# A change to a kernel

A Trainium2 kernel in Tile for eight cores. Each change is traced through the code before it is run; then its result is given, and at the end why.

## The inputs

From the reference program:

~~~python
D_MODEL = 2048
BATCH = 1
SEQ = 256
DEPTH = 2
CHUNK = 64
N_MIXERS = 2
N_LAYERS_A = (DEPTH + 1) // 2
N_LAYERS_B = DEPTH // 2
FOX_HEADS = 16
FOX_HEAD_DIM = D_MODEL // FOX_HEADS
FOX_QKV = FOX_HEADS * FOX_HEAD_DIM
FOX_IN = 3 * FOX_QKV + FOX_HEADS
FOX_Q_BLOCK = 128
FOX_FORGET_BIAS = 3.0
SWA_Q_HEADS = 32
SWA_KV_HEADS = 4
SWA_HEAD_DIM = D_MODEL // SWA_Q_HEADS
SWA_Q = SWA_Q_HEADS * SWA_HEAD_DIM
SWA_KV = SWA_KV_HEADS * SWA_HEAD_DIM
SWA_IN = SWA_Q + 2 * SWA_KV
SWA_WINDOW = 128
SWA_WIN_CHUNKS = SWA_WINDOW // CHUNK
ROPE_THETA = 10000.0
D_FF = 11 * D_MODEL // 4
CONV_WIDTH = 3
EPS = 1e-6
kernel_name = "fox_swa_sink_convglu_hybrid"
_drawn_inputs = setup_float32
def setup_float32(seed: int = 0) -> dict:
    key = jax.random.key(0)
    ks = jax.random.split(key, 17)
    def normal(k, shape, scale):
        return jax.random.normal(k, shape, jnp.float32) * scale
    out_scale = (2 * DEPTH) ** -0.5
    return {
        "x": normal(ks[0], (BATCH, SEQ, D_MODEL), 1.0),
        "attn_norm": 1.0 + normal(ks[1], (DEPTH, D_MODEL), 0.1),
        "ffn_norm": 1.0 + normal(ks[2], (DEPTH, D_MODEL), 0.1),
        "fox_w_in": normal(ks[3], (N_LAYERS_A, D_MODEL, FOX_IN), D_MODEL ** -0.5),
        "fox_f_bias": FOX_FORGET_BIAS + normal(ks[4], (N_LAYERS_A, FOX_HEADS), 0.5),
        "fox_q_norm": 1.0 + normal(ks[5], (N_LAYERS_A, FOX_HEAD_DIM), 0.1),
        "fox_k_norm": 1.0 + normal(ks[6], (N_LAYERS_A, FOX_HEAD_DIM), 0.1),
        "fox_w_out": normal(ks[7], (N_LAYERS_A, FOX_QKV, D_MODEL), FOX_QKV ** -0.5 * out_scale),
        "swa_w_in": normal(ks[8], (N_LAYERS_B, D_MODEL, SWA_IN), D_MODEL ** -0.5),
        "swa_q_norm": 1.0 + normal(ks[9], (N_LAYERS_B, SWA_HEAD_DIM), 0.1),
        "swa_k_norm": 1.0 + normal(ks[10], (N_LAYERS_B, SWA_HEAD_DIM), 0.1),
        "swa_sinks": normal(ks[11], (N_LAYERS_B, SWA_Q_HEADS), 0.5),
        "swa_w_out": normal(ks[12], (N_LAYERS_B, SWA_Q, D_MODEL), SWA_Q ** -0.5 * out_scale),
        "ffn_w_up": normal(ks[13], (DEPTH, D_MODEL, 2 * D_FF), D_MODEL ** -0.5),
        "ffn_conv_w": normal(ks[14], (DEPTH, CONV_WIDTH, D_FF), CONV_WIDTH ** -0.5),
        "ffn_conv_b": normal(ks[15], (DEPTH, D_FF), 0.02),
        "ffn_w_down": normal(ks[16], (DEPTH, D_FF, D_MODEL), D_FF ** -0.5 * out_scale),
    }
def setup_float32(seed=0):
    import zlib
    import numpy as np
    out = dict(_drawn_inputs(seed))
    spreads = {}
    factors = {'fox_q_norm': 3.259,
     'fox_k_norm': 3.726,
     'swa_q_norm': 7.133,
     'swa_k_norm': 7.045,
     'swa_sinks': 8.0,
     'ffn_conv_b': 6.973}
    for name, (base, spread) in spreads.items():
        noise = np.random.default_rng([zlib.crc32(name.encode()), seed]).standard_normal(out[name].shape)
        drawn = base * np.exp(spread * noise) if base else spread * noise
        out[name] = __import__('jax').numpy.asarray(drawn.astype(out[name].dtype))
    for name, factor in factors.items():
        out[name] = (out[name] * factor).astype(out[name].dtype)
    return out
def setup_inputs():
    return {k: jnp.asarray(v).astype(jnp.bfloat16) for k, v in setup_float32(0).items()}
~~~

## The kernel

This version passes the check below. Parts that the changes do not touch are left out, as marked.

~~~python
import numpy as np
import ml_dtypes
from concourse import mybir, bass
BF = mybir.dt.bfloat16
F16 = mybir.dt.float16
F32 = mybir.dt.float32
ACT = mybir.ActivationFunctionType
ALU = mybir.AluOpType
AX = mybir.AxisListType
EPS = 1e-6
D = 2048
NEG = -1e30
# ... lines 13 to 21 left out
def _consts():
    bf = ml_dtypes.bfloat16
    ident = np.eye(128, dtype=np.float32)
# ... lines 25 to 34 left out
    cb = np.concatenate([ident, trineg, negones, causal, swa_a, swa_b], axis=1).astype(bf)
# ... lines 36 to 42 left out
def kernel(tc, ins, outs):
# ... lines 44 to 46 left out
    cb_d = nc.inline_tensor(cb_np, name="cbf")
    cf_d = nc.inline_tensor(cf_np, name="cf32")
    groups = [list(range(8))]
    pid = nc.sync.partition_id()
    pidg = nc.gpsimd.partition_id()
    with (
        tc.sbuf_pool(name="w", bufs=1) as wp,
        tc.sbuf_pool(name="b", bufs=1) as bp,
        tc.sbuf_pool(name="t", bufs=2) as tp,
        tc.psum_pool(name="mm", bufs=5) as mmp,
        tc.psum_pool(name="sm", bufs=3) as smp,
    ):
        def scoped(label):
# ... lines 60 to 69 stand in the diff
            return smp.tile(shape, dt, name=name, tag="sm")
        o_dst = [bp.tile([128, 8, 256], BF, name=f"odst{h}") for h in range(2)]
        x_dst = [bp.tile([128, 8, 256], BF, name=f"xdst{h}") for h in range(2)]
        ag = [[bp.tile([128, 8, 256], BF, name=f"ag{h}{p}") for p in range(3)] for h in range(2)]
        s_dst = [bp.tile([128, 8, 1], F32, name=f"sdst{i}") for i in range(6)]
        shared = [t[:] for t in o_dst + x_dst + ag[0] + ag[1] + s_dst]
        cb = bp.tile([128, 896], BF, name="cb")
        ident16 = bp.tile([128, 128], F16, name="ident16")
        cf = bp.tile([128, 128], F32, name="cf")
        ident = cb[:, 0:128]
        trineg2 = cb[:, 128:384]
        trineg = cb[:, 128:256]
        causal = cb[:, 384:512]
# ... lines 83 to 89 stand in the diff
        sinkb = bp.tile([128, 4], BF, name="sinkb")
        gb = bp.tile([128, 2, 64], BF, name="gb")
        xown = bp.tile([128, 2, 256], BF, name="xown", tag="xtok0")
        ctab = bp.tile([128, 256], F32, name="ctab", tag="xtok1")
        wchain = []
        def wdma(o, i, gate=True):
            d = nc.sync.dma_start(out=o, in_=i)
            if gate and len(wchain) >= 2:
                tc.add_manual_dep(
                    d.ins, wchain[-2].ins.name,
                    mybir.DependencyInfo(mybir.DependencyClass.Sync, mybir.DependencyReason.DATA),
# ... lines 101 to 116 stand in the diff
            g.dma_start(out=xown[:], in_=ins["x"][0, :, bass.ds(pidg * 256, 256)].rearrange("(h p) f -> p h f", p=128))
            g.dma_start(out=cf[:], in_=cf_d[:, 0:128])
            g.dma_start(out=sinkb[:], in_=ins["swa_sinks"][0, bass.ds(pidg * 4, 4)].partition_broadcast(128))
            g.dma_start(out=gb[:, 0, :], in_=ins["swa_q_norm"][0, :].partition_broadcast(128))
            g.dma_start(out=gb[:, 1, :], in_=ins["swa_k_norm"][0, :].partition_broadcast(128))
            g.dma_start(out=ctab[:], in_=cf_d[:, 128:384])
        wfox = wp.tile([128, 16, 770], BF, name="wfox", tag="r1")
        fw = ins["fox_w_in"]
        for c in range(2):
            ks = slice(c * 8, c * 8 + 8)
# ... lines 127 to 133 stand in the diff
        wu = [[None] * 3 for _ in range(2)]
        wd = [None, None]
        def load_up(l):
            t0 = wp.tile([128, 16, 512], BF, name=f"wua{l}")
            t1 = wp.tile([128, 16, 512], BF, name="wub", tag="wub")
            t2 = wp.tile([128, 16, 448], BF, name="wuc", tag="wuc")
            def ld(t, o, col, n):
                for kk in range(2):
                    wdma(t[:, kk * 8:kk * 8 + 8, o:o + n], ins["ffn_w_up"][l, kk * 1024:(kk + 1) * 1024, bass.ds(pid * 704 + col, n)].rearrange("(k p) f -> p k f", p=128))
            ld(t0, 0, 0, 256)
# ... lines 144 to 151 stand in the diff
            for c, (j, ch) in enumerate(((0, 0), (1, 8), (2, 16), (3, 28), (4, 36))):
                wdma(wd[l][:, ch:ch + 8, :], src[j * 128:(j + 1) * 128])
                if j == 2:
                    s4 = src[640:704].rearrange("q (a b) f -> q a b f", b=2)
                    for b in range(2):
                        wdma(wd[l][64 * b:64 * b + 64, 24:28, :], s4[:, :, b, :])
        gconv = bp.tile([128, 6, 258], BF, name="gconv")
        nc.vector.memset(gconv[:, :, 0:2], 0.0)
        nc.vector.tensor_copy(ident16[:], ident)
        ones = bp.tile([128, 1], BF, name="ones")
        nc.vector.memset(ones[:], 1.0)
        mhalf = bp.tile([128, 8], F32, name="mhalf")
        nc.vector.memset(mhalf[:], -0.5)
        kz = [bp.tile([128, 2, 128], F16, name=f"kz{h}") for h in range(2)]
        vz = [bp.tile([128, 2, 128], BF, name=f"vz{h}") for h in range(2)]
        for h in range(2):
# ... lines 168 to 178 stand in the diff
            for t in range(6):
                n = 128 if t < 5 else 64
                nc.tensor.transpose(ps[0:n, t, :], crow[:, t * 128:t * 128 + n], ident[0:8, 0:8])
            nc.vector.tensor_copy(cprm[:, 0:5, :], ps[:, 0:5, :])
            nc.vector.tensor_copy(cprm[0:64, 5, :], ps[0:64, 5, :])
        def cw(l, j, t):
            return cprm[:, t, l * 3 + j:l * 3 + j + 1]
        def cbias(l, t):
            return cprm[:, t, 6 + l:7 + l]
        xT = wp.tile([128, 16, 256], F16, name="xT", tag="r3")
        @scoped('prep_x')
        def prep_x(h):
            hs = slice(h * 128, h * 128 + 128)
            xn = ag[h][1][:].rearrange("p r f -> p (r f)").bitcast(F16)
            ss = tp.tile([128, 1], F32, name="ssx")
            nc.scalar.activation(xn, xraw[h], ACT.Square, scale=float(D) ** -0.5, accum_out=ss[:])
            vx = tp.tile([128, 1], F32, name="vx0")
# ... lines 196 to 215 stand in the diff
            for h in range(2):
                for m in range(2):
                    nc.tensor.transpose(ps[:, m, h * 128:h * 128 + 128], xown[:, h, m * 128:m * 128 + 128], ident)
            nc.vector.tensor_copy(xres[:], ps[:])
        kT = bp.tile([128, 2, 256], F16, name="kT")
# ... lines 221 to 236 stand in the diff
            nk = 128 * (h + 1)
            ssq = tp.tile([128, 4], F32, name="ssq")
            junk = tp.tile([128, 128], BF, name="junkq")
            for i in range(4):
                nc.scalar.activation(junk[:], pq[:, i * 128:(i + 1) * 128], ACT.Square, accum_out=ssq[:, i:i + 1])
            vq = tp.tile([128, 4], F32, name="vq")
# ... lines 243 to 266 stand in the diff
            S = sm([128, 2, nk], name="S")
            for i in range(2):
                nc.tensor.matmul(S[:, i, :], lhsT=qT[:, i, :], rhs=kT[:, i, 0:nk], start=True, stop=False)
                for p in range(2):
                    if h == 1:
# ... lines 272 to 277 stand in the diff
            den = tp.tile([128, 2], F32, name="den")
            for i in range(2):
                nc.scalar.activation(P[:, i, :], S[:, i, :], ACT.Exp, bias=nm[:, i:i + 1], accum_out=den[:, i:i + 1])
            rden = tp.tile([128, 2], F32, name="rden")
            nc.vector.reciprocal(rden[:], den[:])
            for i in range(2):
                nc.vector.tensor_scalar(P[:, i, :], P[:, i, :], rden[:, i:i + 1], None, ALU.mult)
            nt = h + 1
            pp = sm([128, 2, nt, 128], F16, name="pp")
# ... lines 287 to 298 stand in the diff
        kzT = bp.tile([128, 2, 256], F16, name="kzT")
        T1 = [bp.tile([128, 5, 64], F16, name=f"T1{h}") for h in range(2)]
        T2 = [bp.tile([128, 5, 64], F16, name=f"T2{h}") for h in range(2)]
        def prep_swa():
            nc.vector.tensor_scalar(nsink[:], sinkb[:], -1.0, None, ALU.mult)
            nc.vector.tensor_scalar(gb[:, 0, :], gb[:, 0, :], 0.125, None, ALU.mult)
            for h in range(2):
                for T, c in ((T1, 0), (T2, 1)):
                    tab = ctab[:, (h * 2 + c) * 64:(h * 2 + c + 1) * 64]
                    nc.vector.tensor_tensor(T[h][:, 0:4, :], tab.unsqueeze(1).to_broadcast([128, 4, 64]), gb[:, 0, :].unsqueeze(1).to_broadcast([128, 4, 64]), ALU.mult)
                    nc.vector.tensor_tensor(T[h][:, 4, :], tab, gb[:, 1, :], ALU.mult)
        @scoped('swa_in')
        def swa_in(h, w):
            ps = mm([128, 384], name="psw")
            xd = x_dst[h][:].rearrange("p r f -> p (r f)")
# ... lines 314 to 319 stand in the diff
            nk = 128 * (h + 1)
            nt = h + 1
            sq = tp.tile([128, 320], BF, name="sq", tag="sq", bufs=1)
            nc.scalar.activation(sq[:], ps[:, 0:320], ACT.Square)
            ssq = tp.tile([128, 5], F32, name="ssq5")
            nc.vector.tensor_reduce(ssq[:], sq[:].rearrange("p (a b) -> p a b", b=64), AX.X, ALU.add)
            evx = tp.tile([128, 1], F32, name="evx")
            nc.vector.tensor_scalar(evx[:], vx, EPS, None, ALU.mult)
            vq = tp.tile([128, 5], F32, name="vq5")
            nc.vector.tensor_scalar(vq[:], ssq[:], 1.0 / 64, evx[:], ALU.mult, ALU.add)
# ... lines 330 to 334 left out
            m1 = tp.tile([128, 5, 64], F32, name="m1", tag="m1", bufs=1)
            m2 = tp.tile([128, 5, 64], F32, name="m2", tag="m2", bufs=1)
            nc.vector.tensor_tensor(m1[:], p3, T1[h][:], ALU.mult)
            nc.vector.tensor_tensor(m2[:], p3, T2[h][:], ALU.mult)
            qr = tp.tile([128, 5, 64], F16, name="qr", tag="qr", bufs=1)
            nc.vector.tensor_tensor(qr[:, :, 0:32], m1[:, :, 0:32], m2[:, :, 32:64], ALU.subtract)
            nc.vector.tensor_tensor(qr[:, :, 32:64], m1[:, :, 32:64], m2[:, :, 0:32], ALU.add)
            for i in range(2):
                nc.vector.tensor_scalar(kz[h][:, i, i * 64:i * 64 + 64], qr[:, 4, :], rq[:, 4:5], None, ALU.mult)
            pt = sm([128, 4, 128], F16, name="pts")
# ... lines 345 to 353 stand in the diff
                S = sm([128, 2, nk], name="Ssw")
                for i in range(2):
                    nc.tensor.matmul(S[:, i, :], lhsT=qT[:, pr, :], rhs=kzT[:, i, 0:nk], start=True, stop=False)
# ... lines 357 to 362 stand in the diff
            es = tp.tile([128, 4], F32, name="es")
            nc.vector.tensor_tensor(es[:], nm[:], nsink[:], ALU.subtract)
            nc.scalar.activation(es[:], es[:], ACT.Exp)
            P = tp.tile([128, 4, nk], F16, name="Psw", tag="P", bufs=1)
            den = tp.tile([128, 4], F32, name="den4")
            for i in range(4):
                nc.scalar.activation(P[:, i, :], Ss[i // 2][:, i % 2, :], ACT.Exp, bias=nm[:, i:i + 1], scale=rq[:, i:i + 1], accum_out=den[:, i:i + 1])
            nc.vector.tensor_tensor(den[:], den[:], es[:], ALU.add)
            rden = tp.tile([128, 4], F32, name="rden4")
            nc.vector.reciprocal(rden[:], den[:])
            for i in range(4):
                nc.vector.tensor_scalar(P[:, i, :], P[:, i, :], rden[:, i:i + 1], None, ALU.mult)
            pp = sm([128, 4, nt, 128], F16, name="pps")
# ... lines 376 to 381 stand in the diff
            po = sm([128, 2, 128], name="pos")
            for pr in range(2):
                n = 0
                for i in range(2):
# ... lines 386 to 391 stand in the diff
        @scoped('out_proj')
        def out_proj(h, w):
            hs = slice(h * 128, h * 128 + 128)
            ps = mm([128, 2, 128], name="pso")
            od = o_dst[h][:].rearrange("p r f -> p (r f)")
            for m in range(2):
# ... lines 398 to 416 stand in the diff
            rx = tp.tile([128, 1], F32, name="rx")
            nc.gpsimd.tensor_tensor(rx[:], vx[:], mhalf[:, 0:1], ALU.pow)
            return vx, rx
        @scoped('bcast_r')
        def bcast_r(rx):
# ... lines 422 to 464 stand in the diff
                for i in range(4 if half else 8):
                    yield p, (2 * i if half else i), q * 128, c0 + i
# ... lines 467 to 490 stand in the diff
            xtok[h] = bp.tile([128, 256], F32, name=f"xtok{h}", tag=f"xtok{h}")
            ps = sm([128, 2, 128], name="pxt")
# ... lines 493 to 498 stand in the diff
                s = sems.pop()
                n = cc.remote_dma_broadcast_einops(dst[:], src, remote_sem=s, repeat="R p f -> S p R f")
# ... lines 501 to 572 stand in the diff
~~~

## The check

Each version is built for the chip and then run in the instruction-level simulator with its race detector on. The run must end, and the outputs must be finite and agree with the reference within bounds. A version can fail by a data race, a semaphore race, a deadlock, NaN or inf, wrong values, a read of memory that it has not written, or a refusal by the build. The simulator fills memory that was never written with NaN and refuses most reads of bytes that still belong to an earlier tile. Tile gives a tile its slot at its first write; tiles of one tag take their slots in the order in which the code first writes them, while other ready work may be reordered; a deadlock over slots is found when the kernel is built.

## Change 1, to the kernel above

~~~diff
--- before.py
+++ after.py
@@ -60,10 +60,34 @@
             def deco(f):
                 def g(*a):
                     t = "".join(str(v) for v in a if isinstance(v, int))
-                    with nc.named_scope(f"{label}_{t}"):
-                        return f(*a)
+                    it = f(*a)
+                    while True:
+                        with nc.named_scope(f"{label}_{t}"):
+                            try:
+                                v = next(it)
+                            except StopIteration as e:
+                                return e.value
+                        yield v
                 return g
             return deco
+        def run(it):
+            while True:
+                try:
+                    next(it)
+                except StopIteration as e:
+                    return e.value
+        def weave(main, side):
+            done = [False, False]
+            val = [None, None]
+            while not all(done):
+                for i, it in enumerate((main, side)):
+                    if not done[i]:
+                        try:
+                            next(it)
+                        except StopIteration as e:
+                            done[i] = True
+                            val[i] = e.value
+            return val
         def mm(shape, dt=F32, name="mmt"):
             return mmp.tile(shape, dt, name=name, tag="mm")
         def sm(shape, dt=F32, name="smt"):
@@ -83,7 +107,7 @@
         swam = [cb[:, 512:640], cb[:, 640:896]]
         identf = cf[:, 0:128]
         xraw = [ag[h][0][:].rearrange("p r f -> p (r f)") for h in range(2)]
-        rows = bp.tile([26, 128], BF, name="rows")
+        rows = bp.tile([16, 128], BF, name="rows")
         crow = bp.tile([8, 704], BF, name="crow")
         fb = bp.tile([128, 2], BF, name="fb")
         nsink = bp.tile([128, 4], F32, name="nsink")
@@ -101,16 +125,18 @@
                     reason="pace",
                 )
             wchain.append(d)
+        g = nc.gpsimd
+        nc.scalar.dma_start(out=cb[:, 0:128], in_=cb_d[:, 0:128])
         nc.sync.dma_start(out=xraw[0], in_=ins["x"][0, 0:128, :])
-        nc.scalar.dma_start(out=cb[:], in_=cb_d[:, :])
+        nc.scalar.dma_start(out=rows[0:16, :], in_=ins["attn_norm"][0, :].rearrange("(a b) -> a b", b=128))
         nc.sync.dma_start(out=xraw[1], in_=ins["x"][0, 128:256, :])
-        g = nc.gpsimd
-        g.dma_start(out=rows[0:16, :], in_=ins["attn_norm"][0, :].rearrange("(a b) -> a b", b=128))
-        g.dma_start(out=rows[24:25, :], in_=ins["fox_q_norm"][0:1, :])
-        g.dma_start(out=rows[25:26, :], in_=ins["fox_k_norm"][0:1, :])
+        orow = bp.tile([10, 128], BF, name="orow")
         for i, nm in enumerate(("attn_norm", "ffn_norm")):
-            g.dma_start(out=rows[16 + 4 * i:20 + 4 * i, :], in_=ins[nm][:, bass.ds(pidg * 256, 256)].rearrange("l (a b) -> l a b", b=128))
+            g.dma_start(out=orow[4 * i:4 * i + 4, :], in_=ins[nm][:, bass.ds(pidg * 256, 256)].rearrange("l (a b) -> l a b", b=128))
+        g.dma_start(out=orow[8:9, :], in_=ins["fox_q_norm"][0:1, :])
+        g.dma_start(out=orow[9:10, :], in_=ins["fox_k_norm"][0:1, :])
         g.dma_start(out=fb[:], in_=ins["fox_f_bias"][0, bass.ds(pidg * 2, 2)].partition_broadcast(128))
+        g.dma_start(out=cb[:, 128:896], in_=cb_d[:, 128:896])
         def late_loads():
             g.dma_start(out=crow[0:6, :], in_=ins["ffn_conv_w"].rearrange("l j f -> (l j) f"))
             g.dma_start(out=crow[6:8, :], in_=ins["ffn_conv_b"][:, :])
@@ -127,7 +153,7 @@
             rs = slice(c * 1024, (c + 1) * 1024)
             for q in range(3):
                 wdma(wfox[:, ks, q * 256:(q + 1) * 256], fw[0, rs, bass.ds(pid * 256 + q * 2048, 256)].rearrange("(k p) f -> p k f", p=128), gate=False)
-            if c == 1:
+            if c == 0:
                 nc.sync.dma_start(out=wfox[:, :, 768:770], in_=fw[0, :, bass.ds(pid * 2 + 6144, 2)].rearrange("(k p) f -> p k f", p=128), allow_slow_non_contiguous=True)
         wo = [wp.tile([128, 16, 256], BF, name=f"wo{l}", tag="r2") for l in range(1)]
         wdma(wo[0][:], ins["fox_w_out"][0].rearrange("(k p) f -> p k f", p=128))
@@ -144,8 +170,9 @@
             ld(t0, 256, 5632, 256)
             ld(t1, 0, 256, 448)
             ld(t2, 0, 5632 + 256, 448)
-            nc.vector.tensor_copy(t1[:, :, 448:512], t2[:, :, 384:448])
             wu[l] = [t0, t1, t2]
+        def half_tile(l):
+            nc.vector.tensor_copy(wu[l][1][:, :, 448:512], wu[l][2][:, :, 384:448])
         def load_down(l):
             wd[l] = wp.tile([128, 44, 256], BF, name=f"wd{l}", **({"tag": "r1"} if l else {}))
             src = ins["ffn_w_down"][l].rearrange("(r q) f -> q r f", q=704)
@@ -168,11 +195,16 @@
             nc.vector.memset(kz[h][:], 0.0)
             nc.vector.memset(vz[h][:], 0.0)
         prm = bp.tile([128, 26], F32, name="prm")
-        prm_ps = sm([128, 26], BF, name="prmps")
-        nc.tensor.transpose(prm_ps[:], rows[:, :], ident[0:26, 0:26])
-        nc.vector.tensor_copy(prm[:], prm_ps[:])
         gqk = bp.tile([128, 1], F32, name="gqk")
-        nc.vector.scalar_tensor_tensor(gqk[:], prm[:, 24:25], 128.0 ** -0.5, prm[:, 25:26], ALU.mult, ALU.mult)
+        def prep_attn_norm():
+            prm_ps = sm([128, 16], BF, name="prmps")
+            nc.tensor.transpose(prm_ps[:], rows[:, :], ident[0:16, 0:16])
+            nc.vector.tensor_copy(prm[:, 0:16], prm_ps[:])
+        def prep_own_norm():
+            ps = sm([128, 10], BF, name="prmps2")
+            nc.tensor.transpose(ps[:], orow[:, :], ident[0:10, 0:10])
+            nc.vector.tensor_copy(prm[:, 16:26], ps[:])
+            nc.vector.scalar_tensor_tensor(gqk[:], prm[:, 24:25], 128.0 ** -0.5, prm[:, 25:26], ALU.mult, ALU.mult)
         cprm = bp.tile([128, 6, 8], F32, name="cprm")
         def prep_conv():
             ps = sm([128, 6, 8], BF, name="cprmps")
@@ -196,20 +228,20 @@
             nc.vector.tensor_scalar(vx[:], ss[:], EPS, None, ALU.add)
             rx = tp.tile([128, 1], F32, name="rx0")
             nc.gpsimd.tensor_tensor(rx[:], vx[:], mhalf[:, 0:1], ALU.pow)
+            yield
+            pss = []
             for b in range(2):
                 nc.vector.tensor_scalar(xn[:, b * 1024:(b + 1) * 1024], xraw[h][:, b * 1024:(b + 1) * 1024], rx[:], None, ALU.mult)
                 ps = mm([128, 8, 128], F16, name="xtp")
                 for k in range(8):
                     kk = b * 8 + k
                     nc.tensor.transpose(ps[:, k, :], xn[:, kk * 128:(kk + 1) * 128], ident16[:])
-                if b == 0:
-                    nc.vector.tensor_tensor(xT[:, b * 8:b * 8 + 8, hs], ps[:], prm[:, b * 8:b * 8 + 8].unsqueeze(2).to_broadcast([128, 8, 128]), ALU.mult)
-                else:
-                    for k in range(8):
-                        nc.scalar.activation(xT[:, 8 + k, hs], ps[:, k, :], ACT.Copy, scale=prm[:, 8 + k:9 + k])
-        prep_x(0)
-        prep_x(1)
-        late_loads()
+                pss.append(ps)
+            if h == 0:
+                prep_attn_norm()
+            nc.vector.tensor_tensor(xT[:, 0:8, hs], pss[0][:], prm[:, 0:8].unsqueeze(2).to_broadcast([128, 8, 128]), ALU.mult)
+            for k in range(8):
+                nc.scalar.activation(xT[:, 8 + k, hs], pss[1][:, k, :], ACT.Copy, scale=prm[:, 8 + k:9 + k])
         xres = bp.tile([128, 2, 256], F32, name="xres")
         def prep_res():
             ps = sm([128, 2, 256], BF, name="xrp")
@@ -221,16 +253,36 @@
         vfox = [bp.tile([128, 256], BF, name=f"vfox{h}") for h in range(2)]
         fhl = [bp.tile([128, 2, 2], BF, name=f"fhl{h}") for h in range(2)]
         @scoped('fox_in')
-        def fox_in():
-            pq = [mm([128, 512], name="pq") for _ in range(2)]
-            pv = [mm([128, 258], name="pv") for _ in range(2)]
-            for c in range(2):
-                for h in range(2):
-                    hs = slice(h * 128, h * 128 + 128)
-                    for k in range(c * 8, c * 8 + 8):
-                        nc.tensor.matmul(pq[h][:], lhsT=xT[:, k, hs], rhs=wfox[:, k, 0:512], start=(k == 0), stop=(k == 15))
-                        nc.tensor.matmul(pv[h][:], lhsT=xT[:, k, hs], rhs=wfox[:, k, 512:770], start=(k == 0), stop=(k == 15))
+        def fox_in(h):
+            pq = mm([128, 512], name="pq")
+            pv = mm([128, 256], name="pv")
+            hs = slice(h * 128, h * 128 + 128)
+            for k in range(16):
+                nc.tensor.matmul(pq[:], lhsT=xT[:, k, hs], rhs=wfox[:, k, 0:512], start=(k == 0), stop=(k == 15))
+                nc.tensor.matmul(pv[:], lhsT=xT[:, k, hs], rhs=wfox[:, k, 512:768], start=(k == 0), stop=(k == 15))
+                if k % 4 == 3 and k < 15:
+                    yield
             return pq, pv
+        @scoped('fox_gate')
+        def fox_gate():
+            pf = sm([128, 2, 2], name="pf")
+            for h in range(2):
+                for k in range(16):
+                    nc.tensor.matmul(pf[:, h, :], lhsT=xT[:, k, h * 128:h * 128 + 128], rhs=wfox[:, k, 768:770], start=(k == 0), stop=(k == 15))
+            z = tp.tile([128, 2, 2], F32, name="z")
+            nc.vector.tensor_tensor(z[:], pf[:], fb[:].unsqueeze(1).to_broadcast([128, 2, 2]), ALU.add)
+            az = tp.tile([128, 2, 2], F32, name="az")
+            nc.scalar.activation(az[:], z[:], ACT.Abs)
+            ez = tp.tile([128, 2, 2], F32, name="ez")
+            nc.scalar.activation(ez[:], az[:], ACT.Exp, scale=-1.0)
+            lz = tp.tile([128, 2, 2], F32, name="lz")
+            nc.scalar.activation(lz[:], ez[:], ACT.Ln, bias=1.0)
+            yield
+            lf = tp.tile([128, 2, 2], F32, name="lf")
+            nc.vector.scalar_tensor_tensor(lf[:], z[:], 0.0, lz[:], ALU.min, ALU.subtract)
+            for h in range(2):
+                nc.vector.tensor_copy(fhl[h][:, 0, :], lf[:, h, :])
+                nc.vector.tensor_tensor(fhl[h][:, 1, :], lf[:, h, :], fhl[h][:, 0, :], ALU.subtract)
         @scoped('fox_attn')
         def fox_attn(h, pq, pv):
             hs = slice(h * 128, h * 128 + 128)
@@ -243,24 +295,13 @@
             nc.vector.tensor_scalar(vq[:], ssq[:], 1.0 / 128, EPS, ALU.mult, ALU.add)
             rq = tp.tile([128, 4], F32, name="rq")
             nc.gpsimd.tensor_tensor(rq[:], vq[:], mhalf[:, 0:4], ALU.pow)
-            z = tp.tile([128, 2], F32, name="z")
-            nc.vector.tensor_tensor(z[:], pv[:, 256:258], fb[:], ALU.add)
-            az = tp.tile([128, 2], F32, name="az")
-            nc.scalar.activation(az[:], z[:], ACT.Abs)
-            ez = tp.tile([128, 2], F32, name="ez")
-            nc.scalar.activation(ez[:], az[:], ACT.Exp, scale=-1.0)
-            lz = tp.tile([128, 2], F32, name="lz")
-            nc.scalar.activation(lz[:], ez[:], ACT.Ln, bias=1.0)
-            lf = tp.tile([128, 2], F32, name="lf")
-            nc.vector.scalar_tensor_tensor(lf[:], z[:], 0.0, lz[:], ALU.min, ALU.subtract)
-            nc.vector.tensor_copy(fhl[h][:, 0, :], lf[:])
-            nc.vector.tensor_tensor(fhl[h][:, 1, :], lf[:], fhl[h][:, 0, :], ALU.subtract)
             nc.scalar.activation(vfox[h][:], pv[:, 0:256], ACT.Copy)
             qkn = tp.tile([128, 4, 128], F16, name="qkn", tag="m1", bufs=1)
             nc.vector.tensor_tensor(qkn[:], pq[:].rearrange("p (a b) -> p a b", b=128), rq[:].unsqueeze(2).to_broadcast([128, 4, 128]), ALU.mult)
             pt = sm([128, 4, 128], F16, name="pt")
             for i in range(4):
                 nc.tensor.transpose(pt[:, i, :], qkn[:, i, :], ident16[:])
+            yield
             qT = tp.tile([128, 2, 128], F16, name="qT")
             nc.vector.tensor_scalar(qT[:], pt[:, 0:2, :], gqk[:], None, ALU.mult)
             nc.scalar.activation(kT[:, :, hs], pt[:, 2:4, :], ACT.Copy)
@@ -272,6 +313,7 @@
                         nc.tensor.matmul(S[:, i, :], lhsT=fhl[0][:, p, i:i + 1].to_broadcast([128, 128]), rhs=trineg2, start=False, stop=False)
                     nc.tensor.matmul(S[:, i, nk - 128:nk], lhsT=fhl[h][:, p, i:i + 1].to_broadcast([128, 128]), rhs=trineg, start=False, stop=False)
                 nc.tensor.matmul(S[:, i, nk - 128:nk], lhsT=ident, rhs=causal, start=False, stop=True)
+            yield
             nm = tp.tile([128, 2], F32, name="nm")
             nc.vector.tensor_reduce(nm[:], S[:], AX.X, ALU.max, negate=True)
             P = tp.tile([128, 2, nk], F16, name="P", tag="P", bufs=1)
@@ -287,12 +329,14 @@
             for i in range(2):
                 for t in range(nt):
                     nc.tensor.transpose(pp[:, i, t, :], P[:, i, t * 128:(t + 1) * 128], ident16[:])
+            yield
             PT = tp.tile([128, 2, nt, 128], F16, name="PT", tag="PT", bufs=1)
             nc.vector.tensor_copy(PT[:], pp[:])
             po = sm([128, 2, 128], name="po")
             for i in range(2):
                 for t in range(nt):
                     nc.tensor.matmul(po[:, i, :], lhsT=vfox[t][:, i * 128:(i + 1) * 128], rhs=PT[:, i, t, :], start=(t == 0), stop=(t == nt - 1))
+            yield
             osend = tp.tile([128, 256], BF, name="osend")
             nc.vector.tensor_copy(osend[:], po[:].rearrange("p a b -> p (a b)"))
             return osend
@@ -314,6 +358,7 @@
             for k in range(16):
                 nc.tensor.matmul(ps[:], lhsT=xd[:, k * 128:(k + 1) * 128], rhs=w[:, k, :], start=(k == 0), stop=(k == 15))
             return ps
+            yield
         @scoped('swa_attn')
         def swa_attn(h, ps, vx, rx):
             hs = slice(h * 128, h * 128 + 128)
@@ -345,9 +390,11 @@
             for i in range(2):
                 nc.tensor.transpose(pt[:, i, :], qr[:, 2 * i:2 * i + 2, :].rearrange("p a b -> p (a b)"), ident16[:])
                 nc.tensor.transpose(pt[:, 2 + i, :], kz[h][:, i, :], ident16[:])
+            yield
             qT = tp.tile([128, 2, 128], F16, name="qTs", tag="qT")
             nc.vector.tensor_copy(qT[:], pt[:, 0:2, :])
             nc.scalar.activation(kzT[:, :, hs], pt[:, 2:4, :], ACT.Copy)
+            yield
             mx = tp.tile([128, 4], F32, name="mx")
             Ss = []
             for pr in range(2):
@@ -357,6 +404,7 @@
                     nc.tensor.matmul(S[:, i, :], lhsT=ident, rhs=swam[h], start=False, stop=True)
                 nc.vector.tensor_reduce(mx[:, 2 * pr:2 * pr + 2], S[:], AX.X, ALU.max)
                 Ss.append(S)
+            yield
             nm = tp.tile([128, 4], F32, name="nm4")
             nc.vector.scalar_tensor_tensor(nm[:], mx[:], -1.0, rq[:, 0:4], ALU.mult, ALU.mult)
             nc.vector.tensor_tensor(nm[:], nm[:], nsink[:], ALU.min)
@@ -376,6 +424,7 @@
             for i in range(4):
                 for t in range(nt):
                     nc.tensor.transpose(pp[:, i, t, :], P[:, i, t * 128:(t + 1) * 128], ident16[:])
+            yield
             PT = tp.tile([128, 4, nt, 128], F16, name="PTs", tag="PT", bufs=1)
             nc.vector.tensor_copy(PT[:, 0:2], pp[:, 0:2])
             nc.scalar.activation(PT[:, 2:4], pp[:, 2:4], ACT.Copy)
@@ -386,6 +435,7 @@
                     for t in range(nt):
                         nc.tensor.matmul(po[:, pr, :], lhsT=vz[t][:, i, :], rhs=PT[:, 2 * pr + i, t, :], start=(n == 0), stop=(n == 2 * nt - 1))
                         n += 1
+            yield
             osend = tp.tile([128, 256], BF, name="osend")
             nc.vector.tensor_copy(osend[:], po[:].rearrange("p a b -> p (a b)"))
             return osend
@@ -398,19 +448,22 @@
                 for k in range(16):
                     nc.tensor.matmul(ps[:, m, :], lhsT=w[:, k, m * 128:(m + 1) * 128], rhs=od[:, k * 128:(k + 1) * 128], start=(k == 0), stop=(k == 15))
             nc.vector.tensor_tensor(xres[:, :, hs], xres[:, :, hs], ps[:], ALU.add)
-        @scoped('make_msg')
-        def make_msg(h, gc):
+            yield
+        @scoped('send_x')
+        def send_x(h, gc, i):
             hs = slice(h * 128, h * 128 + 128)
             msg = tp.tile([128, 2, 128], BF, name="msg")
             nc.vector.tensor_tensor(msg[:], xres[:, :, hs], prm[:, gc:gc + 2].unsqueeze(2).to_broadcast([128, 2, 128]), ALU.mult)
             sq = tp.tile([128, 2, 128], BF, name="sqm")
             nc.scalar.activation(sq[:], xres[:, :, hs], ACT.Square, scale=float(D) ** -0.5)
+            gather(x_dst[h], flat(msg))
+            yield
             ps = sm([128, 1], name="pss")
             for m in range(2):
                 nc.tensor.matmul(ps[:], lhsT=sq[:, m, :], rhs=ones[:], start=(m == 0), stop=(m == 1))
             ssm = tp.tile([128, 1], F32, name="ssm")
             nc.vector.tensor_scalar(ssm[:], ps[:], EPS / 8, None, ALU.add)
-            return msg, ssm
+            gather(s_dst[i], ssm[:])
         def recv_stat(i):
             vx = tp.tile([128, 1], F32, name="vx")
             nc.vector.tensor_reduce(vx[:], s_dst[i][:].rearrange("p r f -> p (r f)"), AX.X, ALU.add)
@@ -422,43 +475,63 @@
             ps = sm([128, 128], name="prb")
             nc.tensor.matmul(ps[:], lhsT=rx[:].to_broadcast([128, 128]), rhs=identf, start=True, stop=True)
             rb = tp.tile([128, 128], F32, name="rb")
-            rbh = tp.tile([128, 128], F32, name="rbh")
             nc.scalar.activation(rb[:], ps[:], ACT.Copy)
-            nc.scalar.activation(rbh[:], ps[:], ACT.Copy, scale=0.5)
-            return rb, rbh
-        @scoped('up_mm')
-        def up_mm(l, h, j):
+            return rb
+            yield
+        @scoped('up')
+        def up(l, h, i):
+            JS = (0, 1, 2, 5, 3, 4)
             xd = x_dst[h][:].rearrange("p r f -> p (r f)")
-            ps = mm([128, 2, 128], name="psu")
-            for q in range(2 if j < 5 else 1):
-                if j < 2:
-                    w, o = wu[l][0], q * 256 + j * 128
+            s = h * 128
+            prev = [None]
+            act = None
+            def tail():
+                if prev[0] is None:
+                    return
+                j, n, th, y, u, dst, ps = prev[0]
+                prev[0] = None
+                z = tp.tile([128, 128], BF, name="zz")
+                nc.vector.scalar_tensor_tensor(z[0:n, :], th[0:n, :], 1.0, y[0:n, :], ALU.add, ALU.mult)
+                nc.vector.tensor_tensor(dst[0:n, 0, :], z[0:n, :], u[0:n, :], ALU.mult)
+                if j == 5:
+                    nc.vector.tensor_copy(dst[64:128, 0, :], dst[0:64, 0, :])
+            for idx, j in enumerate(JS):
+                if j == 5 and h == 0:
+                    half_tile(l)
+                ps = mm([128, 2, 128], name="psu")
+                for q in range(2 if j < 5 else 1):
+                    if j < 2:
+                        w, o = wu[l][0], q * 256 + j * 128
+                    else:
+                        w, o = wu[l][1 + q], (j - 2) * 128
+                    for k in range(16):
+                        nc.tensor.matmul(ps[:, q, :], lhsT=w[:, k, o:o + 128], rhs=xd[:, k * 128:(k + 1) * 128], start=(k == 0), stop=(k == 15))
+                if idx == 0:
+                    vx, rx = recv_stat(i)
+                    rb = run(bcast_r(rx))
+                yield
+                if idx % 2 == 0:
+                    act = tp.tile([128, 2, 128], BF, name="actsend")
+                n = 128 if j < 5 else 64
+                nc.vector.tensor_tensor(gconv[0:n, j, 2 + s:130 + s], ps[0:n, 0, :], rb[0:n, :], ALU.mult)
+                y = tp.tile([128, 128], BF, name="y", bufs=3)
+                nc.scalar.activation(y[0:n, :], gconv[0:n, j, 2 + s:130 + s], ACT.Identity, scale=cw(l, 2, j)[0:n], bias=cbias(l, j)[0:n])
+                u = tp.tile([128, 128], BF, name="u", bufs=3)
+                if j < 5:
+                    nc.vector.scalar_tensor_tensor(u[:], ps[:, 1, :], 0.5, rb[:], ALU.mult, ALU.mult)
                 else:
-                    w, o = wu[l][1 + q], (j - 2) * 128
-                for k in range(16):
-                    nc.tensor.matmul(ps[:, q, :], lhsT=w[:, k, o:o + 128], rhs=xd[:, k * 128:(k + 1) * 128], start=(k == 0), stop=(k == 15))
-            return ps
-        @scoped('up_post')
-        def up_post(l, h, j, ps, rb, rbh, dst):
-            n = 128 if j < 5 else 64
-            s = h * 128
-            nc.vector.tensor_tensor(gconv[0:n, j, 2 + s:130 + s], ps[0:n, 0, :], rb[0:n, :], ALU.mult)
-            y = tp.tile([128, 128], BF, name="y", bufs=3)
-            nc.scalar.activation(y[0:n, :], gconv[0:n, j, 2 + s:130 + s], ACT.Identity, scale=cw(l, 2, j)[0:n], bias=cbias(l, j)[0:n])
-            nc.vector.scalar_tensor_tensor(y[0:n, :], gconv[0:n, j, 1 + s:129 + s], cw(l, 1, j)[0:n], y[0:n, :], ALU.mult, ALU.add)
-            nc.vector.scalar_tensor_tensor(y[0:n, :], gconv[0:n, j, s:128 + s], cw(l, 0, j)[0:n], y[0:n, :], ALU.mult, ALU.add)
-            th = tp.tile([128, 128], BF, name="th")
-            nc.scalar.activation(th[0:n, :], y[0:n, :], ACT.Tanh, scale=0.5)
-            u = tp.tile([128, 128], BF, name="u")
-            if j < 5:
-                nc.vector.tensor_tensor(u[:], ps[:, 1, :], rbh[:], ALU.mult)
-            else:
-                nc.vector.tensor_tensor(u[0:64, :], ps[64:128, 0, :], rbh[64:128, :], ALU.mult)
-            z = tp.tile([128, 128], BF, name="zz")
-            nc.vector.scalar_tensor_tensor(z[0:n, :], th[0:n, :], 1.0, y[0:n, :], ALU.add, ALU.mult)
-            nc.vector.tensor_tensor(dst[0:n, :], z[0:n, :], u[0:n, :], ALU.mult)
-            if j == 5:
-                nc.vector.tensor_copy(dst[64:128, :], dst[0:64, :])
+                    nc.vector.scalar_tensor_tensor(u[0:64, :], ps[64:128, 0, :], 0.5, rb[64:128, :], ALU.mult, ALU.mult)
+                tail()
+                if idx % 2 == 0 and idx:
+                    gather(ag[h][idx // 2 - 1], flat(pact))
+                nc.vector.scalar_tensor_tensor(y[0:n, :], gconv[0:n, j, 1 + s:129 + s], cw(l, 1, j)[0:n], y[0:n, :], ALU.mult, ALU.add)
+                nc.vector.scalar_tensor_tensor(y[0:n, :], gconv[0:n, j, s:128 + s], cw(l, 0, j)[0:n], y[0:n, :], ALU.mult, ALU.add)
+                th = tp.tile([128, 128], BF, name="th")
+                nc.scalar.activation(th[0:n, :], y[0:n, :], ACT.Tanh, scale=0.5)
+                prev[0] = (j, n, th, y, u, act[:, idx % 2:idx % 2 + 1, :], ps)
+                pact = act
+            tail()
+            gather(ag[h][2], flat(pact))
         DCH = [(0, 0, 0, 0), (0, 1, 8, 0), (1, 0, 16, 0), (1, 1, 24, 1), (2, 0, 28, 0), (2, 1, 36, 0)]
         def dchunks():
             for p, q, c0, half in DCH:
@@ -467,24 +540,31 @@
         @scoped('pack')
         def pack(h):
             t = ag[h][1][64:128].rearrange("p (a b) f -> p a b f", b=2)
+            yield
             nc.vector.tensor_copy(t[:, :, 0, 128:256], t[:, :, 1, 128:256])
         @scoped('down0')
         def down0(h):
             hs = slice(h * 128, h * 128 + 128)
-            ps = [sm([128, 128], name="psd") for _ in range(2)]
+            ps = [mm([128, 128], name="psd") for _ in range(2)]
+            run(pack(h))
             for n, (p, r, o, c) in enumerate(dchunks()):
                 for m in range(2):
                     nc.tensor.matmul(ps[m][:], lhsT=wd[0][:, c, m * 128:(m + 1) * 128], rhs=ag[h][p][:, r, o:o + 128], start=(n == 0), stop=(n == 43))
+                if n in (11, 23, 35):
+                    yield
             for m in range(2):
                 nc.vector.tensor_tensor(xres[:, m, hs], xres[:, m, hs], ps[m][:], ALU.add)
         @scoped('down1')
         def down1(h):
             ps = mm([128, 256], name="psd1")
+            run(pack(h))
             for n, (p, r, o, c) in enumerate(dchunks()):
                 nc.tensor.matmul(ps[:], lhsT=ag[h][p][:, r, o:o + 128], rhs=wd[1][:, c, :], start=(n == 0), stop=(n == 43))
             y = tp.tile([128, 256], BF, name="yout")
             nc.vector.tensor_tensor(y[:], ps[:], xtok[h][:], ALU.add)
-            return y
+            gather(x_dst[h], y[:])
+            yield
+            yield
         xtok = [None, None]
         @scoped('make_xtok')
         def make_xtok(h):
@@ -493,6 +573,7 @@
             for m in range(2):
                 nc.tensor.transpose(ps[:, m, :], xres[:, m, h * 128:h * 128 + 128], identf)
             nc.vector.tensor_copy(xtok[h][:], ps[:].rearrange("p a b -> p (a b)"))
+            yield
         with tc.collective(replica_groups=groups, shared_outs=shared, sems=30) as cc:
             sems = list(cc.sems)
             def gather(dst, src):
@@ -501,72 +582,103 @@
                 cc.wait_inc(s, n, acquire=[dst[:]])
             def flat(t):
                 return t[:].rearrange("p a b -> p (a b)")
-            def send_x(h, gc, i):
-                msg, ssm = make_msg(h, gc)
-                gather(x_dst[h], flat(msg))
-                gather(s_dst[i], ssm[:])
-            def ffn(l, h, rr):
-                rb, rbh = bcast_r(rr)
-                for p, js in enumerate(((0, 1), (2, 5), (3, 4))):
-                    act = tp.tile([128, 256], BF, name="actsend")
-                    for q, j in enumerate(js):
-                        ps = up_mm(l, h, j)
-                        up_post(l, h, j, ps, rb, rbh, act[:, q * 128:(q + 1) * 128])
-                    gather(ag[h][p], act[:])
-                    if p == 1:
-                        pack(h)
-            pq, pv = fox_in()
-            load_up(0)
-            oA = fox_attn(0, pq[0], pv[0])
-            gather(o_dst[0], oA[:])
-            oB = fox_attn(1, pq[1], pv[1])
-            gather(o_dst[1], oB[:])
-            load_down(0)
-            prep_res()
-            prep_conv()
-            out_proj(0, wo[0])
-            send_x(0, 20, 0)
-            out_proj(1, wo[0])
-            send_x(1, 20, 1)
-            wswa = wp.tile([128, 16, 384], BF, name="wswa", tag="r3")
-            sw = ins["swa_w_in"]
-            wdma(wswa[:, :, 0:256], sw[0, :, bass.ds(pid * 256, 256)].rearrange("(k p) f -> p k f", p=128))
-            for q in range(2):
-                wdma(wswa[:, :, 256 + q * 64:320 + q * 64], sw[0, :, bass.ds((pid // 2) * 64 + 2048 + q * 256, 64)].rearrange("(k p) f -> p k f", p=128))
-            vxA, rxA = recv_stat(0)
-            ffn(0, 0, rxA)
-            wo.append(wp.tile([128, 16, 256], BF, name="wo1", tag="r2"))
-            wdma(wo[1][:], ins["swa_w_out"][0].rearrange("(k p) f -> p k f", p=128))
-            load_up(1)
-            load_down(1)
-            prep_swa()
-            down0(0)
-            send_x(0, 18, 2)
-            vxB, rxB = recv_stat(1)
-            ffn(0, 1, rxB)
-            vx, rx = recv_stat(2)
-            ps = swa_in(0, wswa)
-            oA = swa_attn(0, ps, vx[:], rx[:])
-            gather(o_dst[0], oA[:])
-            down0(1)
-            send_x(1, 18, 3)
-            out_proj(0, wo[1])
-            send_x(0, 22, 4)
-            vx, rx = recv_stat(3)
-            ps = swa_in(1, wswa)
-            oB = swa_attn(1, ps, vx[:], rx[:])
-            gather(o_dst[1], oB[:])
-            make_xtok(0)
-            vxA, rxA = recv_stat(4)
-            ffn(1, 0, rxA)
-            out_proj(1, wo[1])
-            send_x(1, 22, 5)
-            make_xtok(1)
-            vxB, rxB = recv_stat(5)
-            yA = down1(0)
-            gather(x_dst[0], yA[:])
-            ffn(1, 1, rxB)
-            nc.sync.dma_start(out=out[0, 0:128, :], in_=x_dst[0][:].rearrange("p r f -> p (r f)"))
-            yB = down1(1)
-            gather(x_dst[1], yB[:])
-            nc.sync.dma_start(out=out[0, 128:256, :], in_=x_dst[1][:].rearrange("p r f -> p (r f)"))
+            def fox_attn_s(h, pq, pv):
+                o = yield from fox_attn(h, pq, pv)
+                gather(o_dst[h], o[:])
+            def swa_attn_s(h, ps, vx, rx):
+                o = yield from swa_attn(h, ps, vx, rx)
+                gather(o_dst[h], o[:])
+            def steps(it, n):
+                for _ in range(n):
+                    try:
+                        next(it)
+                    except StopIteration:
+                        return
+            with tc.manual_schedule():
+                a = prep_x(0)
+                b = prep_x(1)
+                next(a)
+                next(b)
+                run(a)
+                run(b)
+                late_loads()
+                pqA, pvA = run(fox_in(0))
+                prep_own_norm()
+                gt = fox_gate()
+                next(gt)
+                fB = fox_in(1)
+                aA = fox_attn_s(0, pqA, pvA)
+                next(fB)
+                run(gt)
+                next(aA)
+                next(fB)
+                next(aA)
+                next(fB)
+                pqB, pvB = run(fB)
+                next(aA)
+                prep_res()
+                prep_conv()
+                run(aA)
+                load_up(0)
+                load_down(0)
+                aB = fox_attn_s(1, pqB, pvB)
+                next(aB)
+                next(aB)
+                run(out_proj(0, wo[0]))
+                xA = send_x(0, 20, 0)
+                next(xA)
+                next(aB)
+                run(aB)
+                run(xA)
+                uA = up(0, 0, 0)
+                steps(uA, 2)
+                run(out_proj(1, wo[0]))
+                xB = send_x(1, 20, 1)
+                next(xB)
+                next(uA)
+                run(xB)
+                wswa = wp.tile([128, 16, 384], BF, name="wswa", tag="r3")
+                sw = ins["swa_w_in"]
+                wdma(wswa[:, :, 0:256], sw[0, :, bass.ds(pid * 256, 256)].rearrange("(k p) f -> p k f", p=128))
+                for q in range(2):
+                    wdma(wswa[:, :, 256 + q * 64:320 + q * 64], sw[0, :, bass.ds((pid // 2) * 64 + 2048 + q * 256, 64)].rearrange("(k p) f -> p k f", p=128))
+                prep_swa()
+                run(uA)
+                wo.append(wp.tile([128, 16, 256], BF, name="wo1", tag="r2"))
+                wdma(wo[1][:], ins["swa_w_out"][0].rearrange("(k p) f -> p k f", p=128))
+                uB = up(0, 1, 1)
+                steps(uB, 2)
+                run(down0(0))
+                xA = send_x(0, 18, 2)
+                next(xA)
+                next(uB)
+                run(xA)
+                run(uB)
+                load_up(1)
+                load_down(1)
+                vx, rx = recv_stat(2)
+                ps = run(swa_in(0, wswa))
+                aA = swa_attn_s(0, ps, vx[:], rx[:])
+                weave(down0(1), aA)
+                xB = send_x(1, 18, 3)
+                run(xB)
+                vx, rx = recv_stat(3)
+                run(out_proj(0, wo[1]))
+                xA = send_x(0, 22, 4)
+                next(xA)
+                ps = run(swa_in(1, wswa))
+                run(xA)
+                run(make_xtok(0))
+                aB = swa_attn_s(1, ps, vx[:], rx[:])
+                uA = up(1, 0, 4)
+                weave(uA, aB)
+                run(out_proj(1, wo[1]))
+                xB = send_x(1, 22, 5)
+                run(xB)
+                run(make_xtok(1))
+                uB = up(1, 1, 5)
+                run(uB)
+                run(down1(0))
+                nc.sync.dma_start(out=out[0, 0:128, :], in_=x_dst[0][:].rearrange("p r f -> p (r f)"))
+                run(down1(1))
+                nc.sync.dma_start(out=out[0, 128:256, :], in_=x_dst[1][:].rearrange("p r f -> p (r f)"))
~~~

### Trace

1. The diff in order.
- `scoped` now builds generators; `run` and `weave` are new.
- `rows` shrinks to 16 rows and `orow` [10,128] is new. `cb` is loaded in two parts.
- The gate columns of `wfox` load at `c == 0`.
- `half_tile` leaves `load_up`. `prm` is filled in two parts.
- `prep_x` holds two `mm` tiles and evacuates them late.
- `fox_in` is per half; `fox_gate` takes one `sm` tile `pf`.
- `fox_attn`, `swa_attn` and others gain yields.
- `send_x` absorbs `make_msg`. `rbh` goes.
- `up` replaces `up_mm` and `up_post`. `pack` moves into the down steps, and `psd` moves from `sm` to `mm`.
- The body stands under `tc.manual_schedule()`, in a new order.

2. Does each generator really run? A function without a yield would make `next(it)` raise a TypeError. `swa_in` and `bcast_r` have `yield` after `return`, which is enough. `out_proj`, `make_xtok`, `pack`, `send_x`, `down0`, `down1` and `fox_gate` all yield. `run` returns `e.value`, and `g` passes it on by `return e.value`, so `pqA, pvA = run(fox_in(0))` unpacks two tiles. `recv_stat` and `prep_conv` are plain and called plainly. In `pack` the copy follows the yield, but `run(pack(h))` exhausts it.

3. Are all columns of `prm` written under the same numbers? `orow` 0..3 is attn_norm, 4..7 ffn_norm, 8 and 9 q and k norm. Its transpose lands in `prm[:, 16:26]`, so column 16 + 4i is as before, and 24 and 25 still feed `gqk`. `prep_attn_norm` fills 0..15 inside `prep_x(0)`, before either evacuation. `prep_own_norm` comes before `aA` starts. Outputs are 16 and 10 bf16 columns, both even, so the pairwise transpose write of the Trainium skill's PSUM page stays within the tile. `ident` needs only `cb[:, 0:128]`; the rest arrives by the gpsimd DMA. Both parts have writers.

4. `fox_gate`: two groups share one bank. For h=0, k runs 0..15 to its end; then h=1 starts at k=0. By the PSUM page a start clears bits, not data, and h=0 adds nothing more, so `pf[:, 0, :]` survives. `xT` has both halves by then (`run(a)`, `run(b)`). `fb` broadcast gives [h, head], and `fhl[h][:, 0, :]` reads `lf[:, h, :]`. `run(gt)` precedes the first S of either half. No fault.

5. Can `sm`, three slots taken by its tiles in fixed order, deadlock? It is enough that each tile finds the tile three earlier already fully read in program order; "needs" below names that tile.
- 1 prmps, 2 prmps2, 3 pf, 4 pt, 5 S, 6 pp. Tile 6 needs pf, read by `z` in `next(gt)`.
- 7 xrp needs pt, read by `qT` and `kT`. 8 cprmps needs S, read by Exp. 9 po needs pp, copied to PT just before.
- Second half: 10 pt, 11 S, then after `out_proj` 12 pp (needs po, read by osend), 13 po (needs pt).
- 14 pss (needs S), 15 prb (needs pp), 16 pss (needs po), 17 prb, 18 pss.
- In `weave(down0(1), aA)`: 19 pts, 20 and 21 the two S, 22 pps (needs pts, read one section earlier), 23 pos (needs the first S, read by Exp). `down0` now takes from `mm`, so it adds nothing here.
- 24 and 25 pss, 26 pxt, 27 prb in the first step of `uA`, 28 pts, 29 and 30 S (30 needs prb, read by `rb` at once), 31, 32.
The order holds throughout.

6. `mm`, five slots: the four `xtp` are done before `pqA`. `pqA`, `pvA`, `pqB`, `pvB` are four live. While `down0(0)` runs, one unread `psu` and two `psd` are live, three. In the weaves `psw` plus two `psd`, or `psw` plus `psu`. Never above five.

7. `tp` tiles across suspended generators. Two `prep_x` hold two each of ssx, vx0 and rx0, within 2. `uA` suspended holds one `rb`. `vx` and `rx`: in `weave(uA, aB)`, `recv_stat(4)` takes a second slot while aB still reads those of `recv_stat(3)`; those of `recv_stat(2)` ended with aA. Tags `m1`, `P`, `PT` and `qT` serve only one attention at a time: aA is run out before aB begins, in both layers.

8. `up` by hand, JS = (0,1,2,5,3,4). idx 0: act0 is taken, `tail` returns at once, prev = j 0. idx 1: `tail` writes act0[0]. idx 2: act1 is taken; `tail` writes act0[1]; `gather(ag[h][0], flat(pact))`, with `pact` still act0. idx 4: `tail` finishes j=5 into act1[1] with its copy to 64:128, and `ag[h][1]` is sent. At the end `ag[h][2]` carries j=3 and j=4. These are the pairs of the old code. y and u have three slots and two live; th is taken after `tail`. `act` has two, and act2 waits on the send of act0, issued earlier.
`u` folds 0.5 into `scalar_tensor_tensor`: one PSUM and one SBUF input, so neither the one-PSUM-input rule nor the two-SBUF-quadrant rule is broken. For j=5, PSUM and `rb` both start at 64.

9. `half_tile` at j=5, h=0: is t1 columns 448:512 written before use? The copy precedes the idx 3 matmuls, whose window is 384:512. h=1 reuses it. For l=1, `up(1, 0, 4)` does it anew after `load_up(1)`. `load_up(1)` comes after `run(uB)`, so the `wub` and `wuc` slots are free of readers. `wswa` replaces `xT`, `wo1` replaces `wo0` after both `out_proj`, and `wd1` replaces `wfox`, all after the last readers.

10. Remote writes over bytes still being read, the greatest risk of reordering.
- `ag[0][0]` and `ag[0][1]` are `xraw` and `xn`, and `prep_x` now runs inside the collective. A remote send to them needs x_dst[0] from every core, which needs that core's o_dst[0], which needs `fox_in(0)`, hence xT. For h=1 the same chain goes through o_dst[1] and x_dst[1].
- x_dst[0] by `send_x(0, 18, 2)`: needs `down0(0)`, which needs ag[0][2] of all cores, made after their last `up(0, 0)` matmul.
- x_dst[0] by 22: needs o_dst[0] of all, after `swa_in(0)`. x_dst[1] by 18 and 22: through `down0(1)` and `out_proj(1, wo[1])`.
- ag[0] in layer 1: needs x_dst[0] of all, whose xres includes `down0(0)`. ag[1]: likewise through send 5, whose xres includes `down0(1)`.
- The last x_dst writes need ag of layer 1 from all cores, after `up(1, h)`.
Every reuse is ordered by data. How `gather` orders its send and the wait's engine is partly left out, but all cores send in the same order.

11. Semaphores: 6 x and 6 s sends, 12 ag, 4 o, 2 outputs, total 30, against `sems=30`. Each is popped once; none is left short.

12. Values: `pack` now follows all three gathers, before the half chunks are read. `make_xtok(0)` follows `out_proj(0, wo[1])`; `xtok0` replaces `xown` after `prep_res`, and `xtok1` replaces `ctab` after `prep_swa`. SBUF growth is a few hundred bytes, against 1 KiB freed with `rbh`.

13. Weighing: no fault found. The riskiest new access is the local use of `ag` as `xn` inside the collective, closed by the x_dst chain that `out_proj(0, wo[0])` and `send_x(0, 20, 0)` form. What remains is builder behaviour of `manual_schedule` that the printed lines do not show. The forecast is a pass.

Verdict before the run: it passes the check (chance of passing: 83 in 100).

### Result

The version passed the check.

## Why change 1 passed

A near version deadlocked:

~~~text
concourse.bass_interp.DeadlockException: Deadlock detected!
Tile Ssw_1519 (needed by I-1520, InstMatmult from kernel.py::403) is waiting for a slot of tag 'sm' of pool 'sm' (bufs=3); all of that tag's slots are held by Ssw_1513, psd_1401, psd_1402.
If the tiles on a line above must be live at the same time, raise bufs= for their tag or give some of them another tag.
Core 0, ins I-1521, InstMatmult from kernel.py::404 deadlocked waiting for instruction I-1520, InstMatmult from kernel.py::403 to start in instruction I-1521
Core 0, ins I-1522, InstMatmult from kernel.py::403 deadlocked waiting for instruction I-1521, InstMatmult from kernel.py::404 to start in instruction I-1522
[cut]
~~~

From that version to this one:

~~~diff
--- before.py
+++ after.py
@@ -546,5 +546,5 @@
         def down0(h):
             hs = slice(h * 128, h * 128 + 128)
-            ps = [sm([128, 128], name="psd") for _ in range(2)]
+            ps = [mm([128, 128], name="psd") for _ in range(2)]
             run(pack(h))
             for n, (p, r, o, c) in enumerate(dchunks()):
~~~

The place most likely to break is `weave(down0(1), aA)`. `down0` holds its two `psd` accumulators across three yields (`if n in (11, 23, 35)`) and reads them only after its loop, in its fourth turn.

By its third turn `swa_attn` has freed `pts`, through the `qT` and `kzT` copies of its second turn, and opens two `Ssw` tiles. The line `ps = [mm([128, 128], name="psd") for _ in range(2)]` takes the accumulators from the five-slot pool, where `psw` and two `psd` make three. The attention then has all three `sm` slots: two `Ssw`, then `pps` in the slot `pts` left.

In the near version the same line used `sm`. The message lists that tag's holders as `Ssw_1513, psd_1401, psd_1402`, with `Ssw_1519` waiting. The second `Ssw` needs a `psd` freed, but that `psd` is read only in the next turn of `down0`. `Ssw_1513` is no help, as its Exp comes in the next attention turn.

The deciding rule, that a tile needs a free slot of its tag at its first write, comes from the check's text and the message. That `manual_schedule` keeps the written order is likely from the run; its code is not printed. The near version gives no program, so nothing of it reaches a chip.

The trace in hindsight. The forecast was right. Step 5 decided it: it followed the `sm` tiles through the weave and noted that `down0` "now takes from `mm`"; step 6 bounded `mm` there at three. The near run shows that point was essential.

Step 5 is false in "needs pts, read one section earlier": `pts` is read in `swa_attn`'s second section and `pps` opens in the fourth, two sections later; its conclusion stands. Step 5 also stops three tiles short: `send_x(1, 22, 5)`, `make_xtok(1)` and `up(1, 1, 5)` open a 33rd, 34th and 35th `sm` tile. Each follows a tile of the second `swa_attn`, which has been run out by then, so the order still holds. The 32 `sm` tiles that it numbers, the 30 semaphores, the `act` pairs and the 384:512 window recount correctly.

Step 13 ranked the `ag` reuse above the slots. Step 10 left out the second write of `o_dst`, which the x_dst chain also orders. Step 10 is false in that `gather` is partly left out: its lines are all printed between the kernel and the diff. Its `cc.wait_inc` runs on no engine; it declares the count, and this core's later reads and writes of `dst` wait for it. Step 13 rested on `manual_schedule` code that is not printed; the result settles that for the simulator only.

To carry over. When generators are woven by hand, list for every yield which PSUM tiles stay unread, and check that the other generator's next tiles of the same tag fit without a reader that is issued later. An accumulator held across yields can be kept in a pool that the other side does not exhaust.
